# A change to a kernel

A Trainium2 kernel in raw Bass. Each change is traced through the code before it is run; then its result is given, and at the end why.

## The inputs

From the reference program:

~~~python
D_MODEL = 1024
BATCH = 1
SEQ = 512
DEPTH = 2
CHUNK = 64
HEAD_DIM = 64
GROUP_WIDTH = D_MODEL // 4
N_HEADS = GROUP_WIDTH // HEAD_DIM
ROPE_THETA = 10000.0
NEG_INF = -1e30
A_PREV_CHUNKS = 8
REL_CLIP = 128
MLA_NOPE_DIM = HEAD_DIM
MLA_ROPE_DIM = HEAD_DIM // 2
MLA_V_DIM = HEAD_DIM
MLA_Q_RANK = 192
MLA_KV_RANK = 128
Q_BLOCK = 128
SWA_WINDOW = 128
SWA_PREV_CHUNKS = SWA_WINDOW // CHUNK
SWA_KV_HEADS = 2
MEM_LEN = 256
MEM_HEADS = 4
SPLIT_WIDTHS = (
    GROUP_WIDTH, GROUP_WIDTH, GROUP_WIDTH, GROUP_WIDTH,
    MLA_Q_RANK, MLA_KV_RANK, MLA_ROPE_DIM, GROUP_WIDTH,
    GROUP_WIDTH, SWA_KV_HEADS * HEAD_DIM, SWA_KV_HEADS * HEAD_DIM, GROUP_WIDTH,
    GROUP_WIDTH, GROUP_WIDTH,
)
PROJ_WIDTH = sum(SPLIT_WIDTHS)
MIX_WIDTH = D_MODEL
FOURIER_WIDTH = MIX_WIDTH // 2
N_HEADS_2 = (MIX_WIDTH - FOURIER_WIDTH) // HEAD_DIM
N_KV_HEADS = 2
KV_GROUP = N_HEADS_2 // N_KV_HEADS
WINDOW = 128
BLOCK = 128
D_FF = 2816
CONV_WIDTH = 3
EPS = 1e-6
def setup_inputs(seed=0):
    out = dict(first_inputs(seed))
    for name, value in second_inputs(seed + 1).items():
        if name != "x":
            out[name + "_2"] = value
    return out
def setup_inputs(seed=0):
    import zlib
    import numpy as np
    out = dict(_drawn_inputs(seed))
    spreads = {}
    factors = {'rel_bias': 5.623,
     'mla_q_norm': 8.0,
     'w_uq': 2.736,
     'mla_kv_norm': 8.0,
     'swa_sinks': 8.0,
     'norm1_2': 3.302,
     'b_fourier_2': 3.193,
     'q_norm_2': 7.105,
     'k_norm_2': 7.786,
     'sink_2': 8.0,
     'g_fourier_out_2': 6.106,
     'g_attn_out_2': 5.27,
     'norm2_2': 5.481,
     'conv_b_2': 5.363}
    for name, (base, spread) in spreads.items():
        noise = np.random.default_rng([zlib.crc32(name.encode()), seed]).standard_normal(out[name].shape)
        drawn = base * np.exp(spread * noise) if base else spread * noise
        out[name] = __import__('jax').numpy.asarray(drawn.astype(out[name].dtype))
    for name, factor in factors.items():
        out[name] = (out[name] * factor).astype(out[name].dtype)
    return out
~~~

## The kernel

This version passes the check below. Parts that the changes do not touch are left out, as marked.

~~~python
from contextlib import ExitStack
import numpy as np
import concourse.bass as bass
from concourse import mybir
ALU = mybir.AluOpType
ACT = mybir.ActivationFunctionType
AX = mybir.AxisListType
F32 = mybir.dt.float32
F32R = mybir.dt.float32r
I32 = mybir.dt.int32
P = 128
DEPTH = 2
TOK = 512
DM = 1024
KD = DM // P
TT = TOK // P
# ... lines 17 to 25 left out
FOLD_COLS = 2 * TOK
# ... lines 27 to 41 left out
def segments():
# ... lines 43 to 45 left out
    segs = [(c, end - c, SLOT, "mixed", c, by_act, pieces) for (c, by_act, pieces), (end, _, _) in zip(marks, marks[1:])]
    for l in range(DEPTH):
        if l:
            row = b2_chunk(0, 12) + 12 * (l - 1)
            segs.append((b2_chunk(l, 0), 2, SLOT, "mixed", row, True, 1))
            segs.append((b2_chunk(l, 2), 5, SLOT, "mixed", row + 2, True, PIECES))
            segs.append((b2_chunk(l, 7), 1, SLOT, "mixed", row + 7, "fold", PIECES))
            segs.append((b2_chunk(l, 8), 4, SLOT, "mixed", row + 8, True, PIECES))
        c = b2_chunk(l, 12)
        for n, (f0, nf) in enumerate(HALVES):
            early = 2 if n == 0 else 0
            if early:
                segs.append((c, early, UP_WIDTH, "up", l * FT, True, PIECES))
            segs.append((c + early, nf - early, UP_WIDTH, "up", l * FT + f0 + early, True, 1))
            segs.append((c + nf, KD, nf * P, f"down{n}", l * KD, True, 1))
# ... lines 61 to 77 left out
def b1_units(l):
# ... lines 79 to 85 left out
        units += [[(name, l, 0), (name, l, 1)], [(name, l, 2), (name, l, 3)]]
    units += [[]]
    for t in ("cg0", "cg1"):
        units += [[], [], [], [("w", l, t)]]
# ... lines 90 to 97 stand in the diff
        for name in names:
            b = banks[at[0] % len(banks)]
            take_on(b, name)
            at[0] += 1
# ... lines 102 to 105 left out
    def pair_bank(it):
        return (2, 4)[it["n"] // 2 % 2] + it["par"]
    def interleave(pairs, units, block):
        n, left = 0, list(units)
        for t in range(len(pairs) + 2):
# ... lines 111 to 123 stand in the diff
        assert not left
    for l in range(DEPTH):
        for s in range(2):
            take(*[("w", l, t) for t in W_IN_TILES[2 * s:2 * s + 2]])
# ... lines 128 to 138 left out
    for l in range(DEPTH):
# ... lines 140 to 154 left out
        for h, (f0, nf) in enumerate(HALVES):
# ... lines 156 to 164 left out
def vector_columns():
    cols, at = {}, 0
    def add(name, n):
        nonlocal at
        cols[name] = (at, n)
# ... lines 170 to 172 left out
    for l in range(DEPTH):
        for name, n in (("gq", 2), ("gkv", 1), ("lng", KD), ("lnb", KD), ("sinkc", 4)):
            add((name, l), n)
        for name, n in (("g1", KD), ("bf", 4), ("qn", 1), ("kn", 1), ("sink2", 8), ("gf", 4),
# ... lines 177 to 203 stand in the diff
    ctx = ExitStack()
    with ctx:
        base = -(-nc.sbuf_base // 64) * 64
        at = [base]
        def place(name, shape, dt, offset=None):
# ... lines 209 to 220 left out
        probs = place("probs", [P, 3, TOK], F32)
        probs_t = place("probs_t", [P, 2, TOK], F32)
        tmp = place("tmp", [P, 4, TOK], F32)
        pos_i = place("pos_i", [P, TOK], I32, at[0] - 4 * TOK * 4)
        ident = place("ident", [P, P], F32)
# ... lines 226 to 234 left out
        neg_max = place("neg_max", [P, 2, 8], F32)
        row_sum = place("row_sum", [P, 2, 8], F32)
# ... lines 237 to 246 left out
        def place1(name, shape, dt=F32):
# ... lines 248 to 274 left out
        head_inv = place1("head_inv", [P, 5, TT, 2])
# ... lines 276 to 278 left out
        ya_squares = [tmp[:, 1, :], tmp[:, 2, :], tmp[:, 3, :], probs[:, 0, :]]
        def head_sq(t):
            return (probs[:, 0, :], probs[:, 1, :], probs[:, 2, :], w_fold[:, 0:TOK], w_fold[:, TOK:2 * TOK])[t]
# ... lines 282 to 286 left out
        o_bank = [ctx.enter_context(nc.psum_tensor(f"outs{i}", [P, 512], F32)) for i in range(2)]
        banks += s_bank + o_bank
        sems = {}
        def S(name):
            if name not in sems:
                sems[name] = ctx.enter_context(nc.semaphore(name))
            return sems[name]
        class Chain:
            def __init__(self, eng, name):
                self.eng, self.sem, self.n, self.i, self.per = eng, S(name), 0, None, 0
            def step(self, ins):
# ... lines 298 to 306 left out
        def bank(name):
            return banks[ring[name][1]]
        def wait_full(eng, name, i=None, per=0):
            v = ring[name][0] + 1
            eng.wait_ge(S("ring_full"), v if i is None else i * per + v)
        def freed(name):
            return S(f"ring_freed{ring[name][1]}")
        def wait_taken(eng, name, i=None, per=0):
# ... lines 315 to 331 stand in the diff
                return ka[lo:lo + 64, t, cols]
# ... lines 333 to 340 stand in the diff
                return {"A": va, "B": vb}[b][:, kt, h * 64:h * 64 + 64]
            return {"C": vc, "W": v2}[b][:, kt, it["par"] * 64:it["par"] * 64 + 64]
        block = ctx.enter_context(nc.Block())
        def stream_loop(eng, body, written_out=False):
            for c0, n, width, kind, row, by_act, pieces in segments():
                k = 0
                if n == 2 or c0 == 0:
                    for k in range(2):
                        c = c0 + k
                        body(c % 2, lambda a, c=c: c + a, row + k, lambda a, c=c: c // 2 + a, width, kind, c >= 2, by_act, pieces)
                    k = 2
                pairs = 0 if written_out and kind == "mixed" else (n - k) // 2
                if pairs:
                    with eng.Fori(0, pairs) as i:
                        for s in range(2):
                            c = c0 + k + s
                            body(c % 2, lambda a, c=c: i * 2 + (c + a), i * 2 + (row + k + s),
                                 lambda a, c=c: i + (c // 2 + a), width, kind, True, by_act, pieces)
                for r in range(k + 2 * pairs, n):
                    c = c0 + r
                    body(c % 2, lambda a, c=c: c + a, row + r, lambda a, c=c: c // 2 + a, width, kind, True, by_act, pieces)
        @block.sync
        def _(sp):
# ... lines 364 to 393 left out
            def load(slot, chunk, row, use, width, kind, reuse, by_act, pieces):
                if reuse:
                    sp.wait_ge(S("w_split"), chunk(-1))
                sp.dma_start(w_stage[:, slot, 0:width], dram[kind][row]).then_inc(S(f"w_landed{slot}"), 16)
# ... lines 398 to 403 left out
            def load_constants():
                sp.dma_start(vec[:, :], dram["vec"]).then_inc(S("vec_loaded"), 16)
                sp.dma_start(pos_i[:, :], bass.AP(dram["pos"].tensor, 0, [[0, P], [1, TOK]])).then_inc(S("pos_loaded"), 16)
                for dst, key in ((ident, "ident"), (ones, "ones")):
# ... lines 408 to 412 left out
        @block.gpsimd
        def _(pool):
            pool.wait_ge(S("one_row_set"), 1)
            def split(slot, chunk, row, use, width, kind, reuse, by_act, pieces):
                if not by_act:
# ... lines 418 to 420 left out
                    for n in range(pieces):
                        cols = slice(n * width // pieces, (n + 1) * width // pieces)
                        ins = nc.gpsimd.tensor_tensor(w_hi[:, slot, cols], w_stage[:, slot, cols],
                                                      one_row[:, 0:1].to_broadcast([P, width // pieces]), ALU.mult)
# ... lines 425 to 428 left out
                if by_act == "fold":
                    source, width = w_fold, 2 * FOLD_COLS
                    pool.wait_ge(S(f"w_landed{slot}"), use(0) * 16 + 16)
                    for n in range(pieces):
                        first = n % (pieces // 2) * 2 * FOLD_COLS // pieces
                        cols = slice(first, first + 2 * FOLD_COLS // pieces)
                        mirrored = slice(FOLD_COLS + first, FOLD_COLS + first + 2 * FOLD_COLS // pieces)
                        ins = nc.gpsimd.tensor_tensor(w_fold[:, mirrored if 2 * n >= pieces else cols], w_stage[:, slot, cols],
# ... lines 437 to 443 left out
                for n in range(pieces):
                    cols = slice(n * width // pieces, (n + 1) * width // pieces)
                    ins = nc.gpsimd.tensor_tensor(w_lo[:, slot, cols], source[:, cols], w_hi[:, slot, cols].bitcast(F32), ALU.subtract)
# ... lines 447 to 450 left out
        @block.tensor
        def _(pe):
# ... lines 453 to 459 left out
            def mm(o, lhs, rhs, start, stop, last=False):
                ins = nc.tensor.matmul(o, lhs, rhs, start=start, stop=stop, skip_group_check=True)
                if last:
# ... lines 463 to 467 left out
            def r3(o, lh, ll, rh, rl, start, stop, last=False):
                mm(o, ll, rh, start, False)
                mm(o, lh, rl, False, False)
                mm(o, lh, rh, False, stop, last)
            def acquire(name, i=None, per=0):
                v = ring[name][2]
                if v > 0:
                    pe.wait_ge(freed(name), v if i is None else i * per + v)
                return bank(name)
            def wtile(arr, slot, k, t):
                return arr[:, slot, k * 256 + t * P:k * 256 + t * P + P]
            def proj(name, slot, t, i=None, per=0, ready=None, halves=False, midway=None, other_half=None):
                o = acquire(name, i, per)
# ... lines 481 to 493 left out
            def attention(pairs, l, block, between):
                N = len(pairs)
                for t in range(N + 2):
                    if t < N:
# ... lines 498 to 533 stand in the diff
            def spread_heads(o):
                pe.wait_ge(S("inv_ready"), o + 1)
                b = acquire(("bc", o))
                for qt in range(TT):
                    for par in range(2):
                        c = 4 * par + qt
                        ins = nc.tensor.matmul(b[64 * par:64 * par + 64, qt * P:qt * P + P], row_inv[:, o % 2, c:c + 1].to_broadcast([P, HD]),
                                               ident[:, :], start=True, stop=True, skip_group_check=True)
                ins.then_inc(S("ring_full"), 1)
            def values_ready(it, l):
                for name in [("tv2", l)] if it["branch"] == "W" else [("tv", l, "av0"), ("tv", l, "av1")]:
                    wait_taken(pe, name)
            def operands_ready(it, l):
                if it["branch"] == "W":
                    wait_taken(pe, ("k_bc", l))
                if it["branch"] == "A":
                    for name in [("w", l, t) for t in ("aq0", "aq1", "ak0", "ak1")]:
                        wait_taken(pe, name)
                if it["branch"] == "M":
                    wait_taken(pe, ("w", l, "mq0"))
                    wait_taken(pe, ("w", l, "mq1"))
                if it["branch"] == "C":
                    wait_taken(pe, ("tv", l, "cv"))
                    pe.wait_ge(S("rope_done"), 11 * l + 7)
                if it["branch"] == "B":
# ... lines 559 to 561 left out
            def mean(name, col, tiles, ready, first=True, last=True):
                o = acquire(name) if first else bank(name)
                for k, x in enumerate(tiles):
                    ready(k)
                    rows = x.shape[0]
                    for t in range(TT):
                        ins = nc.tensor.matmul(o[:, col + t:col + t + 1], x[:, t * P:t * P + P], ones[0:rows, 0:1],
                                               start=(first and k == 0 and t == 0), stop=(k == len(tiles) - 1), skip_group_check=True)
                if last:
                    ins.then_inc(S("ring_full"), 1)
            def spread(name, r, col):
                o = acquire(name)
                for t in range(TT):
                    ins = nc.tensor.transpose(o[:, t * P:t * P + P], r[:, col + t:col + t + 1].to_broadcast([P, P]), ident[:, :])
# ... lines 576 to 578 left out
            def transpose_all(name, source, x):
                wait_taken(pe, source)
                o = acquire(name)
                for j in range(TT):
                    ins = nc.tensor.transpose(o[:, j * P:j * P + P], x[:, j * P:j * P + P], ident[:, :])
                ins.then_inc(S("ring_full"), 1)
            def later_projections(l, c0):
                def tile(name, parts, c, w):
                    o = acquire(("w", l, name))
# ... lines 588 to 601 left out
                mean(("lat_ms", l), 0, [tmp[:, 0, :], tmp[0:64, 1, :]], lambda k: None, last=False)
# ... lines 603 to 618 left out
                for h in range(4):
                    o = acquire(("uk", l, h))
# ... lines 621 to 739 left out
            for l in range(DEPTH):
# ... lines 741 to 780 left out
                nc.tensor.matmul(o[:, :], ones[:, 0:1].to_broadcast([P, P]), xt[:, KD - 1, :], start=False, stop=True,
                                 skip_group_check=True).then_inc(S("ring_full"), 1)
# ... lines 783 to 790 left out
            for l in range(DEPTH):
# ... lines 792 to 844 left out
                pe.wait_ge(S("head_inv"), l + 1)
# ... lines 846 to 855 left out
                for n in range(KD // 2):
                    c = c0 + 8 + n
                    begin_chunk(c)
                    o = [acquire(("wo", l, 2 * n + t)) for t in range(2)]
# ... lines 860 to 868 left out
                for h, (f0, nf) in enumerate(HALVES):
# ... lines 870 to 889 left out
                    with pe.Fori(0, 2) as i:
                        for s in range(4):
                            begin_chunk(i * 4 + (c + s))
                            o = acquire(("down", l, h, s), i, 1)
# ... lines 894 to 900 left out
        @block.scalar
        def _(act):
# ... lines 903 to 910 left out
            def round_chunk(c, width=SLOT, half=None, folded=None):
                first, last = (0, width) if half is None else (half * width // 2, (half + 1) * width // 2)
# ... lines 913 to 920 left out
                ins = A(w_hi[:, c % 2, first:last], source[:, first:last], ACT.Copy)
# ... lines 922 to 941 left out
            def rotary_tables():
                for n, table in enumerate((sin64, cos64, sin32, cos32)):
                    act.wait_ge(S("angles"), 2 * (n // 2) + 2)
                    A(table[:, :], g[:, n, :], ACT.Sin).then_inc(S("sines"), 1)
                act.wait_ge(S("sines"), 4)
            def attention(pairs, l, block, take_sums, after_out, between):
# ... lines 948 to 968 stand in the diff
                                A(sink_exp[:, heads], neg_max[:, it["o"] % 2, heads], ACT.Exp, bias=sink).then_inc(S("sink_exp"), 1)
                for _ in between:
                    pass
# ... lines 972 to 975 left out
            def evac(name, dst, func=ACT.Copy, rows=slice(0, P), cols=slice(0, TOK), **kw):
                wait_full(act, name)
                A(dst, bank(name)[rows, cols], func, **kw).then_inc(freed(name), 1)
            for l in range(DEPTH):
                def w(t):
                    return ("w", l, t)
                for t in range(2):
                    evac(w(f"aq{t}"), qa[:, t, :], scale=0.125)
# ... lines 984 to 1005 left out
                for t in range(2):
                    evac(w(f"mq{t}"), qm[:, t, :], scale=0.125)
# ... lines 1008 to 1015 left out
                def later_projections():
# ... lines 1017 to 1025 left out
                    for n, k, name, rows, sq_rows in ((3, 2, "bkv", P, P), (7, 0, "bq0", P, P), (11, 1, "bq1", 96, 64)):
# ... lines 1027 to 1030 left out
                        chain.step(A(raw[0:rows, k, :], bank(w(name))[0:rows, :], ACT.Copy))
# ... lines 1032 to 1037 left out
                    chain.step(A(stat[:, 0:4], bank(("lat_ms", l))[:, 0:4], ACT.Sqrt, bias=V("eps6"), scale=1024.0 / 192))
                    evac(("lat_ms", l), stat[:, 4:8], ACT.Sqrt, cols=slice(4, 8), bias=V("eps6"), scale=1024.0 / 128)
                    yield from until(17)
                    round_chunk(b1_chunk(l, 9), half=1)
# ... lines 1042 to 1048 stand in the diff
                    yield from until(25)
                    evac(w("cq1"), qc[:, 1, :], scale=0.125)
                    yield from until(26)
                    round_chunk(b1_chunk(l, 10), half=0)
# ... lines 1053 to 1063 left out
                    for n in range(2):
                        yield from until(33 + n)
                        for t in (2 * n, 2 * n + 1):
                            evac(("uv", l, t), vb[:, t, :], cols=slice(0, 256))
                    for n in range(2):
                        yield from until(35 + n)
                        for h in (2 * n, 2 * n + 1):
                            evac(("uq", l, h), qb[0:96, h, :], rows=slice(0, 96), scale=SCALE_B)
# ... lines 1072 to 1114 left out
                evac(("var", l), stat[:, 4:8], ACT.Sqrt, cols=slice(0, 4), bias=V("eps5"))
                for k in range(KD):
                    act.wait_ge(S("ln_scaled"), KD * l + k + 1)
                    chain.step(A(xt[:, k, :], xt[:, k, :], ACT.Identity, bias=V(("lnb", l), k)))
                    if l + 1 < DEPTH:
                        A(xh[:, k, :], xt[:, k, :], ACT.Copy).then_inc(S("x_hi"), 1)
                    else:
                        A(xh[:, k, :], xt[:, k, :], ACT.Copy, scale=V(("g1", 0), k)).then_inc(S("x_hi"), 1)
# ... lines 1123 to 1128 left out
            for l in range(DEPTH):
                def norm_std(name, n=4, scale=1.0):
                    wait_full(act, name)
                    A(stat[:, 0:n], bank(name)[:, 0:n], ACT.Sqrt, bias=V("eps6"), scale=scale).then_inc(freed(name), 1)
# ... lines 1133 to 1142 left out
                A(head_inv[:, 4, :, :], head_inv[:, 4, :, :], ACT.Sqrt, bias=V("eps6")).then_inc(S("head_std"), 1)
# ... lines 1144 to 1146 left out
                def u_side(n):
                    name = ("u", l, n % TT, n // TT)
                    wait_full(act, name)
                    A(eo[:, n % 2, 0, :], bank(name)[:, P:2 * P], ACT.Copy, scale=rtok[:, n % TT:n % TT + 1]).then_inc(S("u_side"), 1)
# ... lines 1151 to 1158 left out
                def fourier():
# ... lines 1160 to 1187 left out
                    for ot in range(4):
                        name = ("yP", l, ot)
                        wait_full(act, name)
                        A(yp[:, ot % 2, :], bank(name)[:, 0:SEQF], ACT.Identity, bias=V(("bf", l), ot)).then_inc(freed(name), 1)
# ... lines 1192 to 1210 left out
                for k in range(KD):
                    act.wait_ge(S("mix_normed"), KD * l + k + 1)
                    A(mix_h[:, k, :], g[:, k, :], ACT.Copy).then_inc(S("mix_hi"), 1)
                    if k == 1:
                        wait_full(act, ("ya_ms", l))
                        A(stat[:, 4:8], bank(("ya_ms", l))[:, 0:4], ACT.Sqrt, bias=V("eps6"), scale=2.0).then_inc(freed(("ya_ms", l)), 1)
                    if k in (1, 2):
                        round_chunk(b2_chunk(l, 9), half=k - 1)
                def prepare_norm(names, gain, gl, k):
                    wait_taken(act, names(k))
                    A(g[:, k, :], xt[:, k, :], ACT.Square).then_inc(S("norm_sq"), 1)
                    A(xh[:, k, :], xt[:, k, :], ACT.Copy, scale=V((gain, gl), k)).then_inc(S("x_hi"), 1)
# ... lines 1223 to 1229 left out
                def round_weights(i, c, width):
                    act.wait_ge(S(f"w_landed{c % 2}"), i * 16 + (c // 2 * 16 + 16))
                    act.wait_ge(S("w_used"), i * 2 + (c - 1))
                    A(w_hi[:, c % 2, 0:width], w_stage[:, c % 2, 0:width], ACT.Copy).then_inc(S("w_hi_done"), 1)
                c0 = b2_chunk(l, 12)
                for h, (f0, nf) in enumerate(HALVES):
                    def glu(i, first, width):
                        for s in range(2):
                            f = FT * l + f0 + first + s
                            taps = i * 2 + (f0 + first + s)
                            for v, kind in enumerate(("gate", "val")):
                                act.wait_ge(S("normed"), i * 4 + (2 * f + v + 1))
                                A(g[:, 4 * s + 2 + v, :], bank((kind, l, f0 + first + s))[:, :], ACT.Identity, bias=convw[:, l, taps, 4 * v + 3:4 * v + 4],
                                  scale=convw[:, l, taps, 4 * v + 1:4 * v + 2]).then_inc(S("tap_done"), 1)
# ... lines 1244 to 1246 left out
                            A(o_bank[s][:, :], g[:, 4 * s + 2, :], ACT.Silu).then_inc(S("silu_done"), 1)
                            act.wait_ge(S("prod_done"), i * 2 + (f + 1))
                            A(act_h[:, i * 2 + (first + s), :], o_bank[s][:, :], ACT.Copy).then_inc(S("act_hi"), 1)
# ... lines 1250 to 1277 left out
        @block.vector
        def _(dve):
            v = nc.vector
            chain = Chain(dve, "dve_chain")
            step = chain.step
# ... lines 1283 to 1309 left out
            for l in range(DEPTH):
                step(v.tensor_scalar(neg_sink[:, l, 0:4], V(("sinkc", l), 0, 4), -1.0, None, ALU.mult))
                step(v.tensor_scalar(neg_sink[:, l, 4:12], V(("sink2", l), 0, 8), -1.0, None, ALU.mult))
            step(v.tensor_copy(tmp[:, 0, :], pos_i[:, :]))
            for n, inv in enumerate(("invf64", "invf32")):
                ang, turns, r = g[:, 2 * n, :], tmp[:, 2, :], g[:, 2 * n, :]
                step(v.tensor_scalar(ang, tmp[:, 0, :], V(inv), None, ALU.mult))
                step(v.tensor_scalar(turns, ang, float(1 / TWO_PI), magic, ALU.mult, ALU.add))
                step(v.tensor_scalar(turns, turns, magic, None, ALU.subtract))
                for c in (c1, c2, c3):
                    step(v.scalar_tensor_tensor(out=r, in0=turns, scalar=-c, in1=r, op0=ALU.mult, op1=ALU.add))
                rc = g[:, 2 * n + 1, :]
                step(v.tensor_scalar(rc, r, float(np.pi / 2), None, ALU.add))
                step(v.tensor_scalar(turns, rc, float(np.pi), -TWO_PI, ALU.is_gt, ALU.mult))
                step(v.tensor_tensor(rc, rc, turns, ALU.add))
# ... lines 1325 to 1330 left out
            def rope(swapped, x, rows, cosine, sine, outs, sem):
                v.tensor_tensor(swapped, swapped, sine[rows, :], ALU.mult).then_inc(S("sine_part"), 1)
                sines_done[0] += 1
                step(v.tensor_tensor(x, x, cosine[rows, :], ALU.mult))
                dve.wait_ge(S("sine_part"), sines_done[0])
                for dst in outs:
                    v.tensor_tensor(dst, x, swapped, ALU.add).then_inc(S(sem), 1)
            def attention(pairs, l, block, finish, between, scale_gate=None):
# ... lines 1339 to 1373 stand in the diff
                    return v.tensor_tensor_reduce(out=s, in0=s, in1=bias_r[:, h, w - 1::-1], scale=-1.0, scalar=BIG,
                                                  op0=ALU.add, op1=ALU.min, accum_out=top)
                if b == "B":
                    return v.tensor_tensor_reduce(out=blocks[:, ::-1, :], in0=blocks[:, ::-1, :], in1=masks[:, 1:1 + nb, :], scale=-1.0,
                                                  scalar=BIG, op0=ALU.add, op1=ALU.min, accum_out=top)
                if b == "C":
# ... lines 1380 to 1392 stand in the diff
                    step(v.tensor_tensor(sums, sums, sink_exp[:, :], ALU.add))
                v.reciprocal(row_inv[:, it["o"] % 2, :], sums).then_inc(S("inv_ready"), 1)
            def out_lo(l, n):
                k = OUT_ORDER[n]
# ... lines 1397 to 1404 left out
            def x_lo(k, gain=None):
                dve.wait_ge(S("x_hi"), KD * x_stage[0] + k + 1)
                if gain is None:
                    ins = v.tensor_tensor(xl[:, k, :], xt[:, k, :], xh[:, k, :].bitcast(F32), ALU.subtract)
                else:
                    ins = v.scalar_tensor_tensor(out=xl[:, k, :], in0=xt[:, k, :], scalar=V(gain, k), in1=xh[:, k, :].bitcast(F32),
# ... lines 1411 to 1414 left out
            for l in range(DEPTH):
                dve.wait_ge(S("bias_loaded"), 16 * (l + 1))
                for h in range(4):
                    step(v.tensor_tensor(bias_r[:, h, P - 1::-1], bias_r[:, h, P - 1::-1], masks[:, 1, :], ALU.add))
                full = slice(0, P)
                rr = slice(64, 96)
                def later_projections():
# ... lines 1422 to 1443 left out
                    dve.sem_inc(freed(name), 1)
                    yield from until(22)
                    dve.wait_ge(S("ck_swapped"), 64 * (l + 1))
                    rope(tmp[:, 3, :], kc[:, :], full, cos64, sin64, [kc[:, :]], "rope_done")
# ... lines 1448 to 1454 stand in the diff
                    yield from until(27)
                    dve.wait_ge(S("cq0_swapped"), 64 * (l + 1))
                    rope(tmp[:, 0, :], qc[:, 0, :], full, cos64, sin64, [qc[:, 0, :]], "rope_done")
                    yield from until(32)
# ... lines 1459 to 1468 left out
                def scale_gate(it):
# ... lines 1470 to 1480 left out
                def gate_pair(it, part):
                    n, tile = it["o"] % 8, it["tile"]
                    if part == 0:
                        wait_taken(dve, ("bc", it["o"]))
                        dve.wait_ge(S("pv_done"), it["n"] + 1)
                        v.tensor_tensor(g[:, tile, :], o_bank[it["o"] % 2][:, :], g[:, tile, :], ALU.mult).then_inc(S("out_taken"), 1)
                    elif n == 7:
                        out_lo(l, n)
                attention(PAIRS[l], l, 1, gate_pair, later_projections(), scale_gate)
# ... lines 1490 to 1528 left out
            for l in range(DEPTH):
# ... lines 1530 to 1583 left out
                v.tensor_scalar(head_inv[:, 0:4, :, :], head_inv[:, 0:4, :, :], -1.0, None, ALU.mult).then_inc(S("head_inv"), 1)
# ... lines 1585 to 1588 left out
                def u_fold(n):
                    name, t = ("u", l, n % TT, n // TT), n % TT
                    dve.wait_ge(S("u_side"), 2 * TT * l + n + 1)
                    for part, op in ((1, ALU.add), (2, ALU.subtract)):
                        ins = v.scalar_tensor_tensor(out=eo[:, n % 2, part, :], in0=bank(name)[:, 0:P], scalar=rtok[:, t:t + 1],
# ... lines 1594 to 1641 left out
                def take_pair(it, part):
                    k = it["tile"]
                    if part == 0:
                        wait_taken(dve, ("bc", it["o"]))
                        dve.wait_ge(S("pv_done"), it["n"] + 1)
                        v.tensor_tensor(g[:, 4 + k, :], o_bank[it["o"] % 2][:, :], g[:, 4 + k, :], ALU.mult).then_inc(S("out_taken"), 1)
# ... lines 1648 to 1681 left out
                for h, (f0, nf) in enumerate(HALVES):
                    def glu(i, first):
                        for s in range(2):
# ... lines 1685 to 1699 left out
                            v.tensor_tensor(o_bank[s][:, :], o_bank[s][:, :], g[:, 4 * s + 3, :], ALU.mult).then_inc(S("prod_done"), 1)
# ... lines 1701 to 1726 left out
def head_cols(heads, first=0):
# ... lines 1728 to 1730 left out
def layouts(i):
# ... lines 1732 to 1737 left out
    for l in range(DEPTH):
        w = x["w_in"][l]
        cols = {}
        for name, first in (("aq", 0), ("ak", 256), ("av", 512), ("ag", 768), ("bg", 1376), ("mq", 2400), ("mg", 2656)):
            for t in range(2):
                cols[f"{name}{t}"] = w[:, first + t * P:first + t * P + P]
        for name, first in (("cq", 1632), ("cg", 2144)):
# ... lines 1745 to 1821 left out
    cols, n = vector_columns()
# ... lines 1823 to 1860 left out
~~~

## The check

Each version is built for the chip and then run in the instruction-level simulator with its race detector on. The run must end, and the outputs must be finite and agree with the reference within bounds. A version can fail by a data race, a semaphore race, a deadlock, NaN or inf, wrong values, a read of memory that it has not written, or a refusal by the build. The simulator fills memory that was never written with NaN and refuses most reads of bytes that still belong to an earlier tile. The race detector takes semaphore waits and drains, with what follows from them, as order. Queue order serves between TensorE's matmuls and transposes, except in the row-tile case below; on another engine it does not order a compute instruction's write after an earlier compute instruction's read, whatever the distance. It also counts as data races, when nothing orders them, two engines on one PSUM bank and 32-partition quadrant, reads included; two matmuls from different row tiles of one tiling mode into one bank and quadrant; and two Pool instructions in which different Q7 cores both read or both write the same 16 partitions, the cores being counted from each operand's start partition. A wait on an engine's compute instruction covers its earlier compute instructions. Most reads of SBUF or PSUM bytes last written under another tensor's name are refused, padding included.

## Change 1, to the kernel above

~~~diff
--- before.py
+++ after.py
@@ -90,8 +90,9 @@
     for t in ("bg0", "bg1"):
         units += [[]] * 7 + [[("w", l, t)]]
     return units
-def units_in_step(block, t):
-    return 3 if block == 1 and t < 4 else 2
+def units_in_step(block, pairs, t):
+    spans = len(pairs[t][0]["subs"]) if t < len(pairs) else 1
+    return spans * (3 if block == 1 and t < len(STEPS["A"]) else 2)
 def ring_plan():
     plan, uses, at, places = {}, [0] * 8, [0], [0]
     def take(*names, banks=range(RING)):
@@ -111,13 +112,13 @@
             if t < len(pairs):
                 for it in pairs[t]:
                     plan[("S", it["n"])] = (None, pair_bank(it), uses[pair_bank(it)])
-            if t >= 2 and (t - 2) % TT == TT - 1:
+            if t >= 2 and pairs[t - 2][0]["last"]:
                 take_on(n % 2, ("bc", pairs[t - 2][0]["o"]))
                 n += 1
             if 1 <= t <= len(pairs):
                 for it in pairs[t - 1]:
                     take_on(pair_bank(it), ("T", it["n"]))
-            for _ in range(units_in_step(block, t)):
+            for _ in range(units_in_step(block, pairs, t)):
                 for name in left.pop(0) if left else []:
                     take_on(n % 2, name)
                     n += 1
@@ -177,27 +178,44 @@
                         ("ga", 4), ("g2", KD)):
             add((name, l), n)
     return cols, at
+STEPS = {"A": ((3,), (0, 2), (1,)), "B": ((3,), (0, 2), (1,)), "M": ((0, 1), (2, 3)), "C": ((0, 1), (2, 3)), "W": ((0, 3), (1,), (2,))}
+B1_STEPS, B2_STEPS = 2 * sum(len(STEPS[b]) for b in "AMCB"), 4 * len(STEPS["W"])
+B1_TILES, B2_TILES = 2 * 4 * 2 * TT, 4 * 2 * TT
+def keys_of(branch, qt):
+    if branch == "M":
+        return 0, 2
+    k0 = max(0, qt - 1) if branch in "CW" else 0
+    last = min(TT - 1, qt + 1) if branch == "W" else qt
+    return k0, last + 1 - k0
+def steps_of(branch, groups, n, m, o):
+    out = []
+    for pair, heads, tile in groups:
+        for qts in STEPS[branch]:
+            step = [dict(branch=branch, pair=pair, par=par, tile=tile, sink=branch in "CW", n=n + par, o=o, h=heads[par], subs=[],
+                         first=qts == STEPS[branch][0], last=qts == STEPS[branch][-1]) for par in range(2)]
+            off = 0
+            for qt in qts:
+                k0, nb = keys_of(branch, qt)
+                for it in step:
+                    it["subs"].append(dict(qt=qt, k0=k0, nb=nb, off=off, m=m + it["par"]))
+                off += nb * P
+                m += 2
+            for it in step:
+                it["width"] = off
+            out.append(step)
+            n += 2
+        o += 1
+    return out
 def pairs_block1(l):
     out = []
-    for branch in "AMCB":
-        for pair in range(2):
-            for qt in range(TT):
-                k0 = max(0, qt - 1) if branch == "C" else 0
-                nb = 2 if branch == "M" else qt + 1 - k0
-                n, tile = 64 * l + 2 * len(out), 2 * "ABCM".index(branch) + pair
-                out.append([dict(branch=branch, pair=pair, par=par, qt=qt, tile=tile, k0=k0, nb=nb, sink=branch == "C", n=n + par,
-                                 o=n // 8, h=pair + 2 * par if branch == "C" else 2 * pair + par) for par in range(2)])
+    for b, branch in enumerate("AMCB"):
+        groups = [(pair, [pair + 2 * par if branch == "C" else 2 * pair + par for par in range(2)], 2 * "ABCM".index(branch) + pair)
+                  for pair in range(2)]
+        out += steps_of(branch, groups, 2 * (B1_STEPS * l + len(out)), B1_TILES * l + 4 * TT * b, 8 * l + 2 * b)
     return out
 def pairs_block2(l):
-    out = []
-    for t in range(4):
-        for qt in range(TT):
-            k0 = max(0, qt - 1)
-            nb = min(3, qt + 1) - k0 + 1
-            n = 128 + 32 * l + 2 * len(out)
-            out.append([dict(branch="W", pair=t, par=par, qt=qt, tile=t, k0=k0, nb=nb, sink=True, n=n + par, o=n // 8, h=t + 4 * par)
-                        for par in range(2)])
-    return out
+    groups = [(t, [t, t + 4], t) for t in range(4)]
+    return steps_of("W", groups, 2 * (DEPTH * B1_STEPS + B2_STEPS * l), DEPTH * B1_TILES + B2_TILES * l, 8 * DEPTH + 4 * l)
 def build(nc, dram, out):
     ring = ring_plan()
     vec_cols, n_vec = vector_columns()
@@ -315,17 +333,17 @@
             v = ring[name][2] + 1
             eng.wait_ge(freed(name), v if i is None else i * per + v)
         PAIRS = [pairs_block1(l) for l in range(DEPTH)] + [pairs_block2(l) for l in range(DEPTH)]
-        def per_row(tile, it):
-            c = 4 * it["par"] + it["qt"]
+        def per_row(tile, it, sub):
+            c = 4 * it["par"] + sub["qt"]
             return tile[:, it["o"] % 2, c:c + 1]
-        def q_of(it):
+        def q_of(it, sub):
             b, t, lo = it["branch"], it["pair"], 64 * it["par"]
-            cols = slice(it["qt"] * P, it["qt"] * P + P)
+            cols = slice(sub["qt"] * P, sub["qt"] * P + P)
             if b == "B":
                 return qb[0:96, it["h"], cols]
             return {"A": qa, "C": qc, "M": qm, "W": q2}[b][lo:lo + 64, t, cols]
-        def k_of(it, l):
-            b, t, lo, cols = it["branch"], it["pair"], 64 * it["par"], slice(it["k0"] * P, (it["k0"] + it["nb"]) * P)
+        def k_of(it, sub):
+            b, t, lo, cols = it["branch"], it["pair"], 64 * it["par"], slice(sub["k0"] * P, (sub["k0"] + sub["nb"]) * P)
             if b == "B":
                 return kb[0:96, it["h"], cols]
             if b == "A":
@@ -333,8 +351,8 @@
             if b == "M":
                 return km[lo:lo + 64, t, cols]
             return {"C": kc, "W": k2}[b][lo:lo + 64, cols]
-        def v_of(it, l, j):
-            b, h, kt = it["branch"], it["h"], it["k0"] + j
+        def v_of(it, sub, j):
+            b, h, kt = it["branch"], it["h"], sub["k0"] + j
             if b == "M":
                 return vm[:, kt, h * 64:h * 64 + 64]
             if b in "AB":
@@ -498,36 +516,39 @@
                         it = pairs[t][0]
                         if t == 0 or it["branch"] != pairs[t - 1][0]["branch"]:
                             operands_ready(it, l)
-                        for it in pairs[t]:
-                            nc.tensor.matmul(acquire(("S", it["n"]))[:, 0:it["nb"] * P], q_of(it), k_of(it, l),
-                                             start=True, stop=True, skip_group_check=True).then_inc(S("scores_ready"), 1)
+                        for n in range(len(it["subs"])):
+                            for it in pairs[t]:
+                                sub, o = it["subs"][n], acquire(("S", it["n"])) if n == 0 else bank(("S", it["n"]))
+                                nc.tensor.matmul(o[:, sub["off"]:sub["off"] + sub["nb"] * P], q_of(it, sub), k_of(it, sub),
+                                                 start=True, stop=True, skip_group_check=True).then_inc(S("scores_ready"), 1)
                     if t >= 2:
                         pair = pairs[t - 2]
                         it = pair[0]
-                        if (t - 2) % TT == TT - 1:
+                        if it["last"]:
                             spread_heads(it["o"])
                         for it in pair:
                             wait_taken(pe, ("T", it["n"]))
                         if t == 2:
                             values_ready(it, l)
-                        if (t - 2) % TT == 0 and it["o"] >= 2:
+                        if it["first"] and it["o"] >= 2:
                             pe.wait_ge(S("out_taken"), it["o"] - 1)
-                        for j in range(it["nb"]):
-                            for it in pair:
-                                lo = 64 * it["par"]
-                                ins = nc.tensor.matmul(o_bank[it["o"] % 2][lo:lo + 64, it["qt"] * P:it["qt"] * P + P], v_of(it, l, j),
-                                                       probs_t[:, it["par"], j * P:j * P + P], start=(j == 0), stop=(j == it["nb"] - 1),
-                                                       skip_group_check=True)
-                                if j == it["nb"] - 1:
-                                    ins.then_inc(S("pv_done"), 1)
+                        for n, sub in enumerate(it["subs"]):
+                            cols = slice(sub["qt"] * P, sub["qt"] * P + P)
+                            for j in range(sub["nb"]):
+                                for it in pair:
+                                    lo, c = 64 * it["par"], sub["off"] + j * P
+                                    ins = nc.tensor.matmul(o_bank[it["o"] % 2][lo:lo + 64, cols], v_of(it, sub, j), probs_t[:, it["par"], c:c + P],
+                                                           start=(j == 0), stop=(j == sub["nb"] - 1), skip_group_check=True)
+                                    if n == len(it["subs"]) - 1 and j == sub["nb"] - 1:
+                                        ins.then_inc(S("pv_done"), 1)
                     if 1 <= t <= N:
                         for it in pairs[t - 1]:
-                            pe.wait_ge(S("exp_done"), it["n"] + 1)
+                            pe.wait_ge(S("exp_done"), it["subs"][-1]["m"] + 1)
                             o = acquire(("T", it["n"]))
-                            for j in range(it["nb"]):
-                                ins = nc.tensor.transpose(o[:, j * P:j * P + P], probs[:, it["n"] % 3, j * P:j * P + P], ident[:, :])
+                            for c in range(0, it["width"], P):
+                                ins = nc.tensor.transpose(o[:, c:c + P], probs[:, it["n"] % 3, c:c + P], ident[:, :])
                             ins.then_inc(S("ring_full"), 1)
-                    for _ in range(units_in_step(block, t)):
+                    for _ in range(units_in_step(block, pairs, t)):
                         next(between, None)
                 for _ in between:
                     pass
@@ -948,21 +969,23 @@
                 N = len(pairs)
                 for t in range(N + 4):
                     if t >= 1:
-                        for _ in range(units_in_step(block, t - 1)):
+                        for _ in range(units_in_step(block, pairs, t - 1)):
                             next(between, None)
-                    if t >= 2 and (t - 2) % TT == TT - 1:
+                    if 2 <= t < N + 2 and pairs[t - 2][0]["last"]:
                         take_sums(pairs[t - 2][0])
-                    if t >= 4 and (t - 4) % TT == TT - 1:
+                    if t >= 4 and pairs[t - 4][0]["last"]:
                         after_out(pairs[t - 4][0])
                     if t < N:
-                        for it in pairs[t]:
-                            n, w = it["n"], it["nb"] * P
-                            act.wait_ge(S("max_ready"), n + 1)
-                            if 2 * t + it["par"] >= 3:
-                                wait_full(act, ("T", n - 3))
-                            A(probs[:, n % 3, 0:w], bank(("S", n))[:, 0:w], ACT.Exp, bias=per_row(neg_max, it),
-                              scale=1.0 if it["branch"] == "M" else -1.0, accum_out=per_row(row_sum, it)).then_inc(S("exp_done"), 1)
-                        if it["sink"] and it["qt"] == TT - 1:
+                        for i in range(len(pairs[t][0]["subs"])):
+                            for it in pairs[t]:
+                                n, sub = it["n"], it["subs"][i]
+                                cols = slice(sub["off"], sub["off"] + sub["nb"] * P)
+                                act.wait_ge(S("max_ready"), sub["m"] + 1)
+                                if i == 0 and 2 * t + it["par"] >= 3:
+                                    wait_full(act, ("T", n - 3))
+                                A(probs[:, n % 3, cols], bank(("S", n))[:, cols], ACT.Exp, bias=per_row(neg_max, it, sub),
+                                  scale=1.0 if it["branch"] == "M" else -1.0, accum_out=per_row(row_sum, it, sub)).then_inc(S("exp_done"), 1)
+                        if it["sink"] and it["last"]:
                             for it in pairs[t]:
                                 heads = slice(4 * it["par"], 4 * it["par"] + 4)
                                 sink = V(("sinkc" if it["branch"] == "C" else "sink2", l), it["h"])
@@ -1042,7 +1065,7 @@
                     yield from until(20)
                     evac(w("cq0"), qc[:, 0, :], scale=0.125)
                     yield from until(24)
-                    act.wait_ge(S("pv_done"), 64 * l + 16)
+                    act.wait_ge(S("pv_done"), 2 * (B1_STEPS * l + 2 * len(STEPS["A"])))
                     for k, (j, rows) in enumerate(((0, P), (1, 64), (2, P))):
                         act.wait_ge(S("lat_normed"), 3 * l + k + 1)
                         A(lat_h[0:rows, j, :], raw[0:rows, j, :], ACT.Copy).then_inc(S("lat_hi"), 1)
@@ -1339,35 +1362,36 @@
                 N = len(pairs)
                 for t in range(N + 5):
                     if t >= 1:
-                        for _ in range(units_in_step(block, t - 1)):
+                        for _ in range(units_in_step(block, pairs, t - 1)):
                             next(between, None)
                     if t < N:
-                        for it in pairs[t]:
-                            dve.wait_ge(S("scores_ready"), it["n"] + 1)
-                            mask_and_max(it, l).then_inc(S("max_ready"), 1)
+                        for n in range(len(pairs[t][0]["subs"])):
+                            for it in pairs[t]:
+                                dve.wait_ge(S("scores_ready"), it["subs"][n]["m"] + 1)
+                                mask_and_max(it, it["subs"][n], l).then_inc(S("max_ready"), 1)
                     if 1 <= t <= N:
                         pair = pairs[t - 1]
-                        if pair[0]["qt"] == TT - 1:
+                        if pair[0]["last"]:
                             row_sums(pair)
                         for it in pair:
-                            n, w = it["n"], it["nb"] * P
+                            n, w = it["n"], it["width"]
                             wait_full(dve, ("T", n))
                             if t >= 2:
                                 dve.wait_ge(S("pv_done"), n - 1)
                             v.tensor_copy(probs_t[:, it["par"], 0:w], bank(("T", n))[:, 0:w]).then_inc(freed(("T", n)), 1)
-                    if scale_gate and t >= 2 and (t - 2) % TT == TT - 1:
+                    if scale_gate and 2 <= t < N + 2 and pairs[t - 2][1]["last"]:
                         scale_gate(pairs[t - 2][1])
-                    if t >= 3 and (t - 3) % TT == TT - 1:
+                    if 3 <= t < N + 3 and pairs[t - 3][1]["last"]:
                         finish(pairs[t - 3][1], 0)
-                    if t >= 4 and (t - 4) % TT == TT - 1:
+                    if 4 <= t < N + 4 and pairs[t - 4][1]["last"]:
                         finish(pairs[t - 4][1], 1)
                 for _ in between:
                     pass
-            def mask_and_max(it, l):
-                w, nb, b, h = it["nb"] * P, it["nb"], it["branch"], it["h"]
-                s, top = bank(("S", it["n"]))[:, 0:w], per_row(neg_max, it)
+            def mask_and_max(it, sub, l):
+                w, nb, b, h = sub["nb"] * P, sub["nb"], it["branch"], it["h"]
+                s, top = bank(("S", it["n"]))[:, sub["off"]:sub["off"] + w], per_row(neg_max, it, sub)
                 blocks = s.rearrange("p (b c) -> p b c", c=P)
-                m0 = it["k0"] - it["qt"] + 1
+                m0 = sub["k0"] - sub["qt"] + 1
                 if b == "M":
                     return v.tensor_reduce(top, s, AX.X, ALU.max, negate=True)
                 if b == "A":
@@ -1380,13 +1404,13 @@
                     return v.tensor_tensor_reduce(out=blocks, in0=blocks, in1=masks[:, m0:m0 + nb, :], scale=-1.0,
                                                   scalar=neg_sink[:, l, h:h + 1], op0=ALU.add, op1=ALU.min, accum_out=top)
                 return v.tensor_tensor_reduce(out=blocks, in0=blocks, in1=masks[:, 5 + m0:5 + m0 + nb, :],
-                                              scale=head_inv[:, it["pair"], it["qt"], it["par"]:it["par"] + 1],
+                                              scale=head_inv[:, it["pair"], sub["qt"], it["par"]:it["par"] + 1],
                                               scalar=neg_sink[:, l, 4 + h:5 + h], op0=ALU.add, op1=ALU.min, accum_out=top)
             sinks = [0]
             def row_sums(pair):
                 it = pair[1]
                 sums = row_sum[:, it["o"] % 2, :]
-                dve.wait_ge(S("exp_done"), it["n"] + 1)
+                dve.wait_ge(S("exp_done"), it["subs"][-1]["m"] + 1)
                 if it["sink"]:
                     sinks[0] += 2
                     dve.wait_ge(S("sink_exp"), sinks[0])
@@ -1448,7 +1472,7 @@
                     dve.wait_ge(S("kr_swapped"), 32 * (l + 1))
                     rope(tmp[rr, 2, :], raw[rr, 1, :], rr, cos32, sin32, [kb[rr, h, :] for h in range(4)], "rope_done")
                     yield from until(25)
-                    dve.wait_ge(S("pv_done"), 64 * l + 16)
+                    dve.wait_ge(S("pv_done"), 2 * (B1_STEPS * l + 2 * len(STEPS["A"])))
                     for k, (j, rows) in enumerate(((0, P), (1, 64), (2, P))):
                         dve.wait_ge(S("lat_hi"), 3 * l + k + 1)
                         v.tensor_tensor(lat_l[0:rows, j, :], raw[0:rows, j, :], lat_h[0:rows, j, :].bitcast(F32), ALU.subtract).then_inc(S("lat_split"), 1)
~~~

### Trace

1. The diff, in order.
- `units_in_step` takes `pairs` and multiplies by the number of subs in the step.
- `ring_plan` places `("bc", o)` by `last` instead of `% TT`.
- `STEPS`, `keys_of` and `steps_of` pack several query tiles into one step. An item now owns one S bank, one T bank and a `subs` list with `off` and `m`.
- `per_row`, `q_of`, `k_of` and `v_of` take a sub.
- PE attention: one score matmul per sub into columns `off:` of the same bank, each incrementing `scores_ready`. `pv_done` rises once per item, and transposes cover `width`.
- ACT attention: one Exp per sub, waiting for `max_ready` at `m + 1`.
- DVE attention: one `mask_and_max` per sub, waiting for `scores_ready` at `m + 1`. T copies stay per item, and `row_sums` waits on the last `m`.
- Two `pv_done` thresholds for the latents become `2 * (B1_STEPS * l + 2 * len(STEPS["A"]))`.

2. Widths. Branch A has nb = qt+1. Step (3,) gives 4 blocks, (0,2) gives 1+3 = 4, and (1,) gives 2. B is the same. M gives 2+2 twice. C gives 1+2 = 3, then 2+2 = 4. W gives nb 2,3,3,2 for qt 0..3, so (0,3) = 4, (1,) = 3, (2,) = 3. The largest is 512 fp32, which is one PSUM bank of 2 KiB, and `probs` and `probs_t` rows hold TOK = 512. No operand leaves its bank or row.

3. Counters. `B1_STEPS` = 2*(3+2+2+3) = 20, so block 1 has 40 items per layer. `B1_TILES` = 2*4*2*4 = 64 subs per layer. Items in layer 0: t=0 has n=0,1; t=1 has n=2,3; t=2 has n=4,5. For subs: t=0 has m=0,1; t=1 sub qt 0 has m=2,3 and sub qt 2 has m=4,5; t=2 has m=6,7. The pair then ends at m=8, which agrees with `n // 8` per o in the old scheme. PE issues for t=1 in the order sub 0 par 0, sub 0 par 1, sub 1 par 0, sub 1 par 1, raising `scores_ready` to 3, 4, 5, 6. The waits `m + 1` are 3, 4, 5, 6, so the values match. Branch starts are m = 16b and o = 2b, which also match: two groups of 8 subs per branch.

4. Does `pv_done` still mean the right thing? It rises once per item, at the last sub's last j. The DVE copy for item n waits `n - 1`. The earlier item with the same par is n-2, whose increment brings the count to n-1. That closes the reuse of `probs_t`. In the PV loop, `it` is left as the second item of the pair when `it["subs"]` is read, but qt, off, k0 and nb are equal for both pars, so the slices are right. The latent threshold is 12 at l=0: A has 6 steps of 2 items, n = 0..11. At l=1 it is 52, and 40 items came first. Both agree.

5. Is there a deadlock early? Units on PE: t=0 gives 3, t=1 gives 6, t=2 gives 3, t=3 gives 3 only under `t < len(STEPS["A"])`; since that is 3, t=3 gives 2. Totals are 3, 9, 12, 14, 18, 20, 24, 28. Latent work at 24 or 25 falls near t=6 or t=7, consumed by ACT and DVE one iteration later. PV of pair 5, which brings `pv_done` to 12, is at PE t=7 and needs the T copy that DVE makes at its t=6. A DVE wait in its t=7 or t=8 units comes after that copy. The generator bodies behind `until` are partly left out, so this cannot be fully closed, but nothing printed forms a cycle. Iterations t=0 and t=1 do not touch it.

6. The new sharing of an S bank is the next question: what keeps PE off a bank while DVE is on it? Take t=1, par 0, n=2. `pair_bank` gives `(2, 4)[2 // 2 % 2] + 0` = bank 4; par 1 has bank 5. PE issues:
- m=2, `o[:, 0:128]` of bank 4, `scores_ready` 3;
- m=3, bank 5, columns 0:128, `scores_ready` 4;
- m=4, bank 4 again, `o[:, off:off + nb*P]` = columns 128:512, `scores_ready` 5;
- m=5, bank 5, columns 128:512.

For n=1 the code takes `bank(("S", it["n"]))` rather than `acquire`, so there is no wait for bank 4 between m=2 and m=4.

7. DVE at t=1 executes `dve.wait_ge(S("scores_ready"), 3)` and then `mask_and_max`, whose `tensor_tensor_reduce` has `out=s, in0=s` over bank 4, columns 0:128, all 128 partitions. Value 3 is reached on completion of m=2. The matmul m=4 writes the same bank 4, all four quadrants, and nothing orders it before or after that DVE instruction: DVE waits for 3, not 5, and PE waits for nothing from DVE. The columns are disjoint, but the Trainium skill's PSUM page says two engines on one bank and quadrant collide whatever the address, with wrong reads and dropped writes, and that the guard must be by bank. The race check counts the same. This is a PSUM bank conflict.

8. Does a wait elsewhere cover it? PE's next waits are for `exp_done` and T, after m=5 has been issued, so they order later work only. DVE's previous waits are for t=0. In the old code each bank got one score matmul per item, and DVE waited for exactly that one, so the conflict is new.

9. ACT against DVE. ACT waits `max_ready` at m+1 = 3, then runs Exp reading bank 4, columns 0:128. DVE goes on with sub 1: after `scores_ready` 5 it reads and writes bank 4, columns 128:512. DVE does not wait for `exp_done`, and ACT does not wait for max 5. This is a second pair of engines on one bank, all quadrants, unordered. It repeats in each two-sub step: A, B, M, C and W (0,3).

10. Remaining places. `probs` slot n % 3: ACT waits `wait_full` on T of n-3 at i == 0, and later subs follow it on the same queue in other columns, so the slot is free. T transposes wait for the last sub's `m + 1`, and the wait covers ACT's earlier instructions, so both Exps are done. `row_sums` waits on the last `m` of par 1, which covers every accumulator column of the group. PV into `o_bank` keeps separate columns per qt; the first j has `start=True`, and each qt group closes before the next, so cleared bits hurt no open sum. `sink_exp` reads `neg_max` after the last step's waits on `max_ready`, by which point all four qt columns are written.

11. Weighing. Widths, counts and values are consistent, so wrong indexing is not expected. The collisions of steps 7 and 9 are certain as unordered accesses on every schedule, and the first is met at the second step of block 1 in layer 0, before any place where a hang might lie. The forecast is a data race on a shared score bank, between the second sub's matmul on PE and the first sub's mask on DVE, with DVE against ACT right behind it.

Verdict before the run: it fails with a data race (chance of passing: 4 in 100).

### Result

The version failed with a data race.

~~~text
PsumBankConflict: PSUM bank conflict (core 0): DVE READ(scores0) and the earlier PE WRITE(scores0) both use PSUM bank 4, partitions 0-31, and nothing orders them: the earlier instruction is PE instruction #415 and engine DVE is only synchronized with PE instructions through #413.
Prior Instruction I-1448 :  PE Matmult out=[dt.float32@scores0_set+128:[[512, 128], [1, 384]]] in=[dt.float32@ka_81_set:[[1024, 64], [1, 384]], dt.float32@qa_80_set+256:[[1024, 64], [1, 128]]] start_tensor_calc=True stop_tensor_calc=True tile_size=(64, 128) tile_position=(0, 0)  update:S[scores_ready]++1
Current Instruction I-10154 : DVE TENSOR_TENSOR_REDUCE_ADD_MIN wait:S[scores_ready]>=3 out=[dt.float32@scores0_set:[[512, 128], [1, 128]], dt.float32@neg_max_70_set:[[16, 128], [1, 1]]] in=[dt.float32@scores0_set:[[512, 128], [1, 128]], dt.float32@bias_r_63_set+127:[[2048, 128], [-1, 128]], 300000000000000000000000000000000000000, -1] isa_opcode=174 verify=True op_name=TENSOR_TENSOR_REDUCE_ADD_MIN rd1_en=True subdim=0 shape=CustomDveShape.TTSS imm2=0.0 row=1 perf_max=0 stateful=False 
~~~

## Trying a fix

Step 7 found this fault: the DVE reduce waits for `scores_ready` 3, reached by PE #413, while PE #415 writes columns 128:512 of bank 4. Step 9 found the matching DVE-to-ACT gap. Both consumers need waits covering the item's last sub.

~~~diff
--- before.py
+++ after.py
@@ -981,5 +981,5 @@
                                 n, sub = it["n"], it["subs"][i]
                                 cols = slice(sub["off"], sub["off"] + sub["nb"] * P)
-                                act.wait_ge(S("max_ready"), sub["m"] + 1)
+                                act.wait_ge(S("max_ready"), it["subs"][-1]["m"] + 1)
                                 if i == 0 and 2 * t + it["par"] >= 3:
                                     wait_full(act, ("T", n - 3))
@@ -1368,5 +1368,5 @@
                         for n in range(len(pairs[t][0]["subs"])):
                             for it in pairs[t]:
-                                dve.wait_ge(S("scores_ready"), it["subs"][n]["m"] + 1)
+                                dve.wait_ge(S("scores_ready"), it["subs"][-1]["m"] + 1)
                                 mask_and_max(it, it["subs"][n], l).then_inc(S("max_ready"), 1)
                     if 1 <= t <= N:
~~~

For n=2 both waits become 5: PE has finished both writes before DVE enters bank 4, and DVE has finished both masks before ACT reads it. PE issues all scores of a step without waiting for that step's masks, and DVE issues all masks without waiting for its Exps, so these waits add no cycle. The main remaining risk is the earlier latent work around units 24 and 25, whose left-out bodies may hide a deadlock or a reuse race. Chance of passing: 66 in 100.

The patched version passed the check.

The pass confirms that nothing else in the version, the latent waits around units 24 and 25 included, fails the check; the patched version was not run on a chip. The patch cures the fault and keeps the packing. It gives up the overlap of a first sub's mask with the same item's second matmul, and of the first Exp with the same item's second mask. No run tested the `max_ready` line alone.

## Why change 1 failed

The deciding rule is on the Trainium skill's PSUM page: two engines on one bank and quadrant at the same time collide whatever the address. Before the change each score bank had one matmul, one mask and one Exp per item, each waiting for the one before it. The page reports error status 1004, wrong reads and dropped writes on trn2, so a chip is exposed whenever the accesses overlap in time (not run).

The trace in hindsight. The forecast of the trace was right, and steps 6 and 7 decided it. Step 9's second fault, ACT's Exp against DVE's mask of the next sub, is in no message. It follows from the same code, and the patched version lacks it because ACT waits for the item's last mask.

Step 5 rested on `until` bodies that are left out. The patched version keeps the unit counts and the latent thresholds of the change, so its pass settles that doubt for the simulator. It also supports steps 2 and 10 on the `off` columns within one bank and on the `wait_full` for T of n-3 that guards `probs`.

To carry over. When a change packs several matmul outputs into one PSUM bank, check that every two accesses by different engines to one bank and quadrant are ordered, in one direction or the other, even where the columns are disjoint. A wait that covers the last earlier access of the other engine is one way, and it is the one taken here.
